# A change to a kernel

A Trainium2 kernel in Tile. Each change is traced through the code before it is run; then its result is given, and at the end why.

## The inputs

From the reference program:

~~~python
D_MODEL = 1024
BATCH = 1
SEQ = 256
DEPTH = 2
HEAD_DIM = 64
N_MIXERS = 4
GROUP_WIDTH = D_MODEL // N_MIXERS
N_HEADS = GROUP_WIDTH // HEAD_DIM
ROPE_THETA = 10000.0
EPS = 1e-6
Q_BLOCK = 128
NEG_INF = -1e30
NSA_CMP_LEN = 32
NSA_CMP_STRIDE = 16
NSA_SLC_LEN = 64
NSA_TOP_N = 16
NSA_WINDOW = 512
NSA_FORCED_LOCAL = 2
DIFF_HALF = HEAD_DIM // 2
MLSTM_CHUNK = 64
MLSTM_CONV = 4
DILATED_PATTERNS = ((128, 1), (512, 4), (2048, 16))
DILATED_PAD = 2048
D_FF = ((8 * D_MODEL + 3 * 256 - 1) // (3 * 256)) * 256
IN_SPLITS = (
    GROUP_WIDTH,
    HEAD_DIM, HEAD_DIM,
    HEAD_DIM, HEAD_DIM,
    HEAD_DIM, HEAD_DIM,
    3 * N_HEADS,
    GROUP_WIDTH, GROUP_WIDTH, GROUP_WIDTH,
    GROUP_WIDTH, GROUP_WIDTH,
    N_HEADS, N_HEADS, GROUP_WIDTH,
    GROUP_WIDTH, GROUP_WIDTH, GROUP_WIDTH,
)
D_IN = sum(IN_SPLITS)
DEPTH_2 = 4
N_MIXERS_2 = 3
N_RET = len(range(0, DEPTH_2, N_MIXERS_2))
N_CF = len(range(1, DEPTH_2, N_MIXERS_2))
RET_HEADS = 4
RET_CHUNK = 128
def setup_inputs(seed=0):
    out = dict(first_inputs(seed))
    for name, value in second_inputs(seed + 1).items():
        if name != "x":
            out[name + "_2"] = value
    return out
def setup_inputs(seed=0):
    import zlib
    import numpy as np
    out = dict(_drawn_inputs(seed))
    spreads = {}
    factors = {'mlstm_norm': 2.957,
     'cf_b_pw1_2': 6.452,
     'cf_b_dw_2': 3.1,
     'cf_ln_b_2': 7.535,
     'cf_b_pw2_2': 4.303}
    for name, (base, spread) in spreads.items():
        noise = np.random.default_rng([zlib.crc32(name.encode()), seed]).standard_normal(out[name].shape)
        drawn = base * np.exp(spread * noise) if base else spread * noise
        out[name] = jnp.asarray(drawn.astype(out[name].dtype))
    for name, factor in factors.items():
        out[name] = (out[name] * factor).astype(out[name].dtype)
    return out
~~~

## The kernel

This version passes the check below. Parts that the changes do not touch are left out, as marked.

~~~python
import math
from collections import deque
from contextlib import ExitStack
import numpy as np
import concourse.bass as bass
import concourse.tile as tile
from concourse import mybir
F32 = mybir.dt.float32
F32R = mybir.dt.float32r
I32 = mybir.dt.int32
AF = mybir.ActivationFunctionType
ALU = mybir.AluOpType
AX = mybir.AxisListType
P = 128
S = 256
D = 1024
NK = D // P
CW = 1024
# ... lines 19 to 21 left out
N_RAW = 6
N_HL = 6
# ... lines 24 to 43 stand in the diff
HD = 64
NEG = -1e30
MAGIC = 0x5F3759DF
EPS = 1e-6
LN_EPS = 1e-5
# ... lines 49 to 52 left out
for _n, _w in (("a_q", 256), ("a_kc", 64), ("a_vc", 64), ("a_ks", 64), ("a_vs", 64), ("a_kw", 64),
               ("a_vw", 64), ("a_g", 12), ("b_q", 256), ("b_k", 256), ("b_v", 256), ("c_u", 256),
# ... lines 55 to 57 left out
def cols(*parts):
    out = []
    for p in parts:
        if isinstance(p, str):
            out.append(_OFF[p])
        else:
            n, a, w = p
            out.append((_OFF[n][0] + a, w))
    return tuple(out)
# ... lines 67 to 122 left out
    at, o = {}, 0
    for n, a in d.items():
        at[n] = (o, a.shape[1])
# ... lines 126 to 137 left out
class Weave:
    def __init__(self):
        self.light, self.inflight, self.heavy = [], [], deque()
# ... lines 141 to 151 left out
    def step(self):
        self.inflight = self._advance(self.inflight)
        room = self.budget
        while self.heavy and self.heavy[0][0] <= room:
# ... lines 156 to 158 left out
        self.light[:] = self._advance(self.light)
class Net:
    def __init__(self, ctx, tc, io):
        self.ctx, self.tc, self.nc, self.io = ctx, tc, tc.nc, io
        self.items = []
        self.chunk, self.pos, self.live = -1, CW, {}
        self.loaded, self.cut, self.raw = 0, 0, {}
# ... lines 166 to 172 stand in the diff
        self.wlo = e(tc.tile_pool(name="wlo", bufs=N_HL))
        self.cst = e(tc.tile_pool(name="cst", bufs=1))
# ... lines 175 to 177 left out
    def load(self, before=()):
# ... lines 179 to 182 left out
        raw = self.wraw.tile([P, CW], F32, name="raw")
        n = max(len(before), 1)
        w = CW // n
        for i in range(n):
            for o, a in before[i:i + 1]:
                self.nc.sync.dma_start(out=o, in_=a)
            self.nc.sync.dma_start(out=raw[:, i * w:i * w + w], in_=self.io["w"][c, :, i * w:i * w + w])
        self.raw[c] = raw
    def split_to(self, piece):
        nc = self.nc
        while self.cut < min(piece, 2 * N_CHUNKS):
            c, s = divmod(self.cut, 2)
            while self.loaded <= c:
                self.load()
            if s == 0:
                self.live[c] = (self.whi.tile([P, CW], F32R, name="hi"), self.wlo.tile([P, CW], F32R, name="lo"))
            hi, lo = self.live[c]
# ... lines 200 to 207 stand in the diff
                while self.loaded < min(c + 1 + N_RAW, N_CHUNKS):
                    self.load()
    def take(self, name, layer, k, colspec):
        n = sum(w for _, w in colspec)
        if self.pos + n > CW:
            self.chunk += 1
            self.pos = 0
            self.live.pop(self.chunk - 1, None)
        self.items.append((self.chunk, self.pos, name, layer, k, colspec))
        self.split_to(2 * self.chunk + (self.pos + n - 1) // PW + 1)
        hi, lo = self.live[self.chunk]
        q = slice(self.pos, self.pos + n)
        self.pos += n
        self.split_to(2 * self.chunk + self.pos // PW + SPLIT_AHEAD)
        return hi[:, q], lo[:, q]
# ... lines 223 to 226 left out
    def g(self, name, dt=F32, i=2):
        return self.gp.tile([P, 512], dt, name=name, tag="g").rearrange("p (i t) -> p i t", i=i)
    def gh(self, name):
        return self.gp.tile([P, 512], F32, name=name, tag="g").rearrange("p (t h d) -> p t h d", t=2, h=4)
    def t(self, shape, name, dt=F32, bufs=1, pool=None):
        return (pool or self.act).tile(list(shape), dt, name=name, tag=name, bufs=bufs)
    @staticmethod
    def steps(n):
        for _ in range(n):
            yield
# ... lines 237 to 242 left out
    def fm_mm(self, out, w, x, start, stop):
        mm = self.nc.tensor.matmul
        mm(out, w[0], x[0], start=start, stop=False, skip_group_check=True)
        mm(out, w[0], x[1], start=False, stop=False, skip_group_check=True)
        mm(out, w[1], x[0], start=False, stop=stop, skip_group_check=True)
# ... lines 248 to 252 left out
    def fm_pair(self, name, layer, specs):
        b = self.bank2("fm")
        for i, sp in enumerate(specs):
            for k in range(NK):
                self.fm_mm(b[:, i, :], self.take(name, layer, k, sp), self.X[k], k == 0, k == NK - 1)
                if k % 4 == 3:
                    yield
        return b
    def fm_first(self, layer, specs):
        bs = [self.bank2("fm") for _ in range(2)]
        mm = self.nc.tensor.matmul
        for k in range(NK):
            hi, lo = self.X[k]
            ws = [self.take(name, layer, k, sp) for name, sp in specs]
            for i, w in enumerate(ws):
                b = bs[i // 2][:, i % 2, :]
                mm(b, w[0], hi, start=k == 0 and i % 2 == 0, stop=False, skip_group_check=True)
                mm(b, w[1], hi, start=False, stop=False, skip_group_check=True)
# ... lines 271 to 277 stand in the diff
        X = self.X
        if n <= 256:
# ... lines 280 to 282 left out
            for k in range(NK):
                ws.append(self.take(name, layer, k, spec))
            for tt in range(2):
                q = slice(tt * P, tt * P + P)
                for k in range(NK):
                    self.tm_mm(outs[tt], ws[k], X[k][0][:, q], X[k][1][:, q], k == 0, k == NK - 1)
                    if k % 4 == 3:
                        yield
        else:
            outs = [self.bank("tm")[:, :n], self.bank("tm")[:, :n]]
            for k in range(NK):
                w = self.take(name, layer, k, spec)
# ... lines 295 to 306 left out
        for _ in range(3):
# ... lines 308 to 313 left out
        for tt in range(2):
# ... lines 315 to 320 left out
    def token_sums(self, b, parts, first, last):
        n = len(parts)
        for i, a in enumerate(parts):
            for tt in range(2):
                self.nc.tensor.matmul(b[tt], a[:, tt * P:tt * P + P], self.ones[:, 0:1],
                                      start=first and i == 0 and tt == 0, stop=last and i == n - 1, skip_group_check=True)
    def row_sums(self, b, parts, first, last):
        for i, a in enumerate(parts):
            self.nc.tensor.matmul(b, self.ones, a, start=first and i == 0, stop=last and i == len(parts) - 1)
# ... lines 330 to 356 left out
    def gain(self, name, i):
        return lambda k: self.vec(name, i + k)
    def split(self, hi, lo, src, g=None):
# ... lines 360 to 366 left out
    def load_consts(self):
# ... lines 368 to 378 left out
        for i, e in enumerate({EPS: 0, LN_EPS: 1}):
# ... lines 380 to 382 left out
        nc.scalar.activation(self.warm, self.ones[:, 0:1], AF.Square)
# ... lines 384 to 387 left out
        self.load()
    def prep(self, j, gain, final=None):
# ... lines 390 to 428 stand in the diff
            v = t[:, 1, :]
            nc.vector.tensor_tensor(v, y1, y1, op=ALU.mult)
            nc.vector.tensor_tensor(v, v, b[:, 1, :], op=ALU.mult)
            self.row_norm(v, D, EPS, rb)
            nc.vector.tensor_tensor(rb, rb, y1, op=ALU.mult)
            self.r = (None, rb)
            yield from self.steps(LAG_X)
            for k in range(NK):
                yield
                xv = self.x[k // 2][:, k % 2, :]
# ... lines 439 to 449 stand in the diff
            d = self.diag(y)
            for _ in range(LAG_COLS[1]):
                yield
            nc.scalar.copy(rb, self.spread(d))
            self.r = (y, rb)
    def have_r(self):
        yield from self.until(lambda: self.r is not None and not self.late)
        y, rb = self.r
        return y, rb, rb[:, None, :].to_broadcast([P, 2, S])
    def acc_banks(self, apart=False):
        return [self.bank2("acc") for _ in range(5 if apart else 4)]
    @staticmethod
    def block(acc, o):
        if o == 7 and len(acc) == 5:
            return acc[4][:, 0, :], True
        return acc[o // 2][:, o % 2, :], o % 2 == 0
    def down(self, acc, name, layer, ks, hs, first, last, done=None):
        for o in range(NK):
            b, opens = self.block(acc, o)
            for k, h in zip(ks, hs):
                self.fm_mm(b, self.take(name, layer, k, ((o * P, P),)), h, first and k == ks[0] and opens, last and k == ks[-1])
            if done:
                done(o)
            if len(ks) > 2 or o % 2:
# ... lines 474 to 480 stand in the diff
                for k, h in zip(ks[2 * half:2 * half + 2], hs[2 * half:2 * half + 2]):
                    self.fm_mm(b, self.take(name, layer, k, ((i * P, P),)), h, first and k == ks[0] and opens, k == ks[3])
# ... lines 483 to 489 left out
    def mlp(self, nb, up, wdown, layer, done, apart=True):
        acc = None
        ks, hs = [], []
        first = True
        for f in range(0, nb, 2):
            hs += yield from up(f)
            ks += [f, f + 1]
            if f >= LAG:
                acc = acc or self.acc_banks(apart)
                yield from self.down(acc, wdown, layer, ks[:2], hs[:2], first, False)
                first = False
                ks, hs = ks[2:], hs[2:]
        yield from self.down_last(acc, wdown, layer, ks, hs, first, done)
    def ffn(self, l):
        nc = self.nc
        ready = []
        def up(f):
# ... lines 507 to 516 stand in the diff
            nc.scalar.activation(t, t, AF.Silu)
            nc.vector.tensor_tensor(t, t, u, op=ALU.mult)
# ... lines 519 to 521 left out
        def done(acc):
            rb2 = self.r[1][:, None, :].to_broadcast([P, 2, S])
            def f(o):
                if o % 2:
                    j = o // 2
                    t = self.g("res")
                    nc.vector.tensor_tensor(t, acc[j], rb2, op=ALU.mult)
                    nc.vector.tensor_tensor(self.x[j], self.x[j], t, op=ALU.add)
                    if l == 0:
                        self.prep(j, self.gain("norm_mix", 8))
                    else:
                        self.prep(j, lambda k: self.gf[:, k:k + 1], self.gain("norm_final", 0))
            return f
        yield from self.mlp(D_FF // P, up, "w_down", l, done, False)
    def mlp2(self, i, done):
        nc = self.nc
        ready = []
        def up(f):
            def sp(q):
                return ((q * P, P),)
# ... lines 542 to 553 left out
        at = self.c1_at
# ... lines 555 to 570 left out
        self.v1 = self.t([P, 2, 4, HD + 1], "v1", pool=pool)
        nc.gpsimd.memset(self.v1, 1.0)
    def late_loads(self):
        for _ in range(LATE):
# ... lines 575 to 579 left out
    def lambdas(self):
# ... lines 581 to 588 left out
        nc.vector.tensor_tensor(self.nlam, sm[:, :, 1], sm[:, :, 0], op=ALU.subtract)
        for l in range(2):
            nc.vector.tensor_scalar(self.nlam[:, l:l + 1], self.nlam[:, l:l + 1], LAM[l], None, op0=ALU.subtract)
# ... lines 592 to 596 left out
    def rope(self, z, n, dim, out):
        nc = self.nc
        cb = self.c("cos" + dim)[:, None, :].to_broadcast([P, n, S])
# ... lines 600 to 606 stand in the diff
        b = yield from self.fm_pair("w_in", l, specs)
        z = self.g(name)
        _, _, rb2 = yield from self.have_r()
        self.nc.vector.tensor_tensor(z, b, rb2, op=ALU.mult)
        return z
# ... lines 612 to 655 left out
    def out_split(self, o, name):
# ... lines 657 to 661 left out
        hi, lo = self.g(name + "_h", F32R), self.g(name + "_l", F32R)
        self.split(hi, lo, b)
        self.mixed.append((int(name[-1]), [(hi[:, f, :], lo[:, f, :]) for f in range(2)]))
    def head_rms(self, h, extra, g):
        nc = self.nc
        sq = self.gh("hr_sq")
        nc.scalar.activation(sq, h, AF.Square)
        v = self.t([P, 8], "hr_v", F32, 2, self.b1)
        nc.vector.reduce_sum(v, sq.rearrange("p t h d -> p (t h) d"), axis=AX.X)
        nc.vector.tensor_scalar(v, v, 1.0 / HD, EPS, op0=ALU.mult, op1=ALU.add)
        y = self.rsqrt(v, 8)
        if extra != 1.0:
            nc.vector.tensor_scalar(y, y, extra, None, op0=ALU.mult)
# ... lines 675 to 681 stand in the diff
        _, _, rb2 = yield from self.have_r()
        nc.vector.tensor_tensor(self.ur[:, :, 3:], cu, rb2, op=ALU.mult)
        qk = []
        for i in range(2):
            a = self.t([P, S], "ml_c%d" % i, F32, 1, p1)
            self.conv(a, self.ur[:, i, :], 4, lambda j: self.vec("conv_w", l * 8 + j * 2 + i), self.vec("conv_b", l * 2 + i))
# ... lines 688 to 697 left out
            s = self.g("ml_qk%d" % i)
            nc.scalar.copy(s, b)
# ... lines 700 to 706 stand in the diff
        nc.vector.tensor_tensor(g, zt[:, :, 0:8], gb[:, None, :].to_broadcast([P, 2, 8]), op=ALU.add)
        ig, fg = g[:, :, 0:4], g[:, :, 4:8]
# ... lines 709 to 713 left out
        nc.vector.scalar_tensor_tensor(lf, fg, 0.0, a, op0=ALU.min, op1=ALU.subtract)
# ... lines 715 to 726 left out
        for tt in range(2):
# ... lines 728 to 737 left out
        for tt in range(2):
# ... lines 739 to 743 left out
        at = {}
# ... lines 745 to 773 left out
        for tt in range(2):
            nc.vector.tensor_copy(den[:, tt, :], o[tt][:, :, HD])
# ... lines 776 to 778 left out
        for tt in range(2):
            nc.vector.tensor_tensor(hh[:, tt], o[tt][:, :, 0:HD], dn[:, tt, :, None].to_broadcast([P, 4, HD]), op=ALU.mult)
        yield
        o_ = ROW["mlstm_norm"] + 256 * l
        g = self.rows[:, o_:o_ + 256].rearrange("p (h d) -> p h d", h=4)[:, None, :, :].to_broadcast([P, 2, 4, HD])
# ... lines 784 to 789 left out
    def nsa_compress(self, zc, box):
        nc, p1 = self.nc, self.b1
# ... lines 792 to 798 stand in the diff
        for w in range(32):
            for i in range(2):
# ... lines 801 to 804 left out
        nc.vector.tensor_copy(self.ccr[:, :, 0:15], b[:, None, 0:15].to_broadcast([P, 4, 15]))
# ... lines 806 to 809 left out
        ks = self.t([P, 16], "ns_ks", F32, 1, p1)
        nc.vector.tensor_copy(ks, b2[:, 0:16])
# ... lines 812 to 814 left out
        box.append(ks)
    def nsa_cmp(self, zq, ksbox, gate, out):
        nc, p1 = self.nc, self.b1
        yield from self.until(lambda: ksbox)
        ks = ksbox[0]
# ... lines 820 to 847 left out
        for tt in range(2):
# ... lines 849 to 853 left out
        for tt in range(2):
# ... lines 855 to 858 left out
    def nsa(self, zkv, zq, zt):
# ... lines 860 to 872 left out
        for br in (1, 2):
            gr = self.group()
            groups.append(gr)
            v = [zt[:, tt, 276 + 64 * (br - 1):340 + 64 * (br - 1)] for tt in range(2)]
# ... lines 877 to 880 left out
        ts = []
        for br in (1, 2):
# ... lines 883 to 887 left out
            for tt in range(2):
                nc.vector.tensor_tensor(t[:, tt], gr["o"][:, tt], rz[:, tt, :, None].to_broadcast([P, 4, HD]), op=ALU.mult)
# ... lines 890 to 896 stand in the diff
        self.out_split(acc, "mix0")
    def nsa_keys(self, zk):
# ... lines 899 to 906 left out
        nc.scalar.copy(kx, b)
# ... lines 908 to 949 left out
    def dilated(self, zq, zk, vt):
# ... lines 951 to 964 left out
        for tt in range(2):
            nc.vector.tensor_tensor(t[:, tt], gr["o"][:, tt], rz[:, tt, :, None].to_broadcast([P, 4, HD]), op=ALU.mult)
        yield
        self.out_split(t.rearrange("p t h d -> p t (h d)"), "mix3")
    def layer1(self, l):
        nc, p1, io = self.nc, self.b1, self.io
        self.l = l
        self.cw = self.t([P, 32, HD], "cw", F32, 1, p1)
        self.cpos = self.t([P, 32], "cpos", F32, 1, p1)
# ... lines 974 to 976 left out
        self.late += [(self.cpos, io["cpos"][l]), (self.cw, io["cw"][l])] + self.late_end
        self.late_end = []
        self.mixed, self.ksbox, self.ns_k = [], [], None
        light = self.weave.light
        light.append(self.late_loads())
# ... lines 982 to 987 stand in the diff
        zkv = self.g("zkv")
        nc.vector.tensor_tensor(zkv, kv, rb2, op=ALU.mult)
        light.append(self.nsa_keys(zkv[:, 1:2, :]))
# ... lines 991 to 996 stand in the diff
            nc.scalar.activation(zt[:, tt, :], t1[tt], AF.Identity, scale=y[:, tt:tt + 1])
        zt_box.append(zt)
# ... lines 999 to 1005 stand in the diff
        for tt in range(2):
            nc.scalar.activation(vt[:, tt, :], t2[tt], AF.Identity, scale=y[:, tt:tt + 1])
        light.append(self.diff(zbq, zbk, vt))
        zdq = yield from self.fm_scaled(l, [cols(("d_q", 0, P)), cols(("d_q", P, P))], "zdq")
        zdk = yield from self.fm_scaled(l, [cols(("d_k", 0, P)), cols(("d_k", P, P))], "zdk")
        light.append(self.dilated(zdq, zdk, vt))
        t3 = yield from self.tm_group("w_in", l, cols("c_o"))
# ... lines 1013 to 1015 left out
        for tt in range(2):
            nc.scalar.activation(co[:, tt, :], t3[tt], AF.Tanh, scale=yh[:, tt:tt + 1])
        co_box.append(co)
        acc = None
# ... lines 1020 to 1024 left out
        for n in range(2):
            yield from self.until(lambda: len(self.mixed) > n)
            yield
            m, hs = self.mixed[n]
            acc = acc or self.acc_banks()
# ... lines 1030 to 1037 left out
        self.f2 = self.t([P, NK], "f2", pool=pool)
        nc.vector.tensor_tensor(self.f2, f, f, op=ALU.mult)
# ... lines 1040 to 1053 left out
        for _ in range(24):
# ... lines 1055 to 1069 left out
        for name, turn, add in (("cos", 0.25, math.pi / 2), ("sin", 0.0, 0.0)):
# ... lines 1071 to 1086 left out
    def ret_head(self, h, j, q, k, v, yn):
        nc, p2, mm = self.nc, self.b2, self.nc.tensor.matmul
# ... lines 1089 to 1093 left out
        a = self.t([P, 384], "rt_a", F32, 2, p2)
        nc.vector.tensor_tensor(a, ab, self.dt[:, h, :], op=ALU.mult)
        yield
        ysb = self.t([P, 4, S], "rt_y", F32, 2, p2)
        sq = [self.g("rt_sq"), self.g("rt_sq")]
        for u in range(2):
# ... lines 1100 to 1102 left out
                mm(b[:, i, :], v[:, 0, c], a[:, 0:S], start=True, stop=False)
                mm(b[:, i, P:S], v[:, 1, c], a[:, S:384], start=False, stop=True)
# ... lines 1105 to 1112 stand in the diff
        self.row_sums(b, [sq[0][:, 0, :]], True, True)
        rs = self.row_norm(b, 512, LN_EPS)
        o = self.t([P, 4, S], "rt_n%d" % h, F32, 1, p2)
        for i in range(4):
            nc.vector.scalar_tensor_tensor(o[:, i, :], ysb[:, i, :], self.vec("gn_g", 16 * j + 4 * h + i), rs, op0=ALU.mult, op1=ALU.mult)
        yn[h] = o
    def retention(self, j, done):
        nc, p2 = self.nc, self.b2
        tr = []
        self.dt = self.t([P, 4, 384], "dt", F32, 1, p2)
        nc.sync.dma_start(out=self.dt.rearrange("p h i -> p (h i)"), in_=self.io["c2"][:, 0:1536])
# ... lines 1124 to 1140 stand in the diff
            return ((base, w),)
        yn, gates, fs = {}, [], iter(range(0, 16, 2))
        for h in range(4):
            if h == 0:
                qb, kb = yield from self.fm_first(j, [("ret_w_in_2", sp(a)) for a in (0, P, D, D + P)])
                vb = yield from self.tm_group("ret_w_in_2", j, sp(2 * D, 512))
                early = []
                for a in (S, D + S)[:RET_PRE]:
                    early.append((yield from self.fm_pair("ret_w_in_2", j, [sp(a), sp(a + P)])))
                _, _, rb2 = yield from self.have_r()
# ... lines 1151 to 1153 left out
            else:
                qb = early.pop(0) if early else (yield from self.fm_pair("ret_w_in_2", j, [sp(S * h), sp(S * h + P)]))
                q = rotary(qb, tr[0], tr[1], "rt_q")
                kb = early.pop(0) if early else (yield from self.fm_pair("ret_w_in_2", j, [sp(D + S * h), sp(D + S * h + P)]))
# ... lines 1158 to 1182 left out
    def conv(self, out, src, taps, w, bias=None):
        for _ in self.conv_steps(out, src, taps, w, bias, taps):
            pass
# ... lines 1186 to 1202 left out
        for _ in range(12):
# ... lines 1204 to 1209 left out
    def conformer(self, j, done):
        nc, p2 = self.nc, self.b2
        mm = nc.tensor.matmul
        cv = [self.t([P, S], "cf_c%d" % c, F32, 1, p2) for c in range(NK)]
        pads = []
        for c in range(NK):
            a = self.t([P, 32 + S], "cf_p%d" % c, F32, 1, p2)
# ... lines 1217 to 1219 left out
        ready, xs = [], {}
        def glu(c, b, rb2):
            t = self.g("ff_t")
            nc.vector.tensor_tensor(t, b, rb2, op=ALU.mult)
            for _ in range(CF_GLU):
                yield
            nc.scalar.activation(t[:, 1, :], t[:, 1, :], AF.Sigmoid, bias=self.vec("b_pw1", 16 * j + 8 + c))
            for _ in range(CF_GLU):
# ... lines 1228 to 1234 stand in the diff
                nc.scalar.dma_start(out=x[:, g, :], in_=src)
            xs[c] = x
        def conv(c):
            yield from self.until(lambda: c in xs)
            b = self.bank("cf")[:, :S]
            x = xs.pop(c)
            for m in range(8):
                for g in range(4):
                    mm(b[32 * g:32 * g + 32, :], self.dg[:, 32 * c + 8 * g + m, :], x[:, g, 4 * m:4 * m + S], start=m == 0, stop=m == 7)
                if m % 4 == 3:
                    yield
            return b
        m0, sq, folded = [], {}, []
        total = [self.t([P, S], "cf_sum%d" % i, F32, 1, p2) for i in range(2)]
        def moments(c, e):
            e.tensor_tensor(cv[c], cv[c], m0[0], op=ALU.subtract)
            sq[c] = pads[c][:, 0:S]
            nc.scalar.activation(sq[c], cv[c], AF.Square)
        def fold(c, e):
            folded.append(c)
            if len(folded) > 1:
                for t, a in zip(total, (cv, sq)):
                    e.tensor_tensor(t, a[folded[0]] if len(folded) == 2 else t, a[c], op=ALU.add)
        def after(c, b):
            nc.scalar.activation(cv[c], b, AF.Identity, bias=self.vec("b_dw", c))
            yield
            if c == 1:
                b = self.bank("cm0")[:, :S]
                for n in range(2):
                    mm(b, self.mean1, cv[n], start=n == 0, stop=n == 1)
                m0.append(self.t([P, S], "cf_m0", F32, 1, p2))
                nc.scalar.activation(m0[0], b, AF.Identity, scale=NK / 2.0)
                yield
            for n in (0, 1) if c == 1 else (c,) if c else ():
                moments(n, nc.vector)
                yield
                fold(n, nc.vector)
# ... lines 1272 to 1291 stand in the diff
        nc.scalar.activation(cv[last], b, AF.Identity, bias=self.vec("b_dw", last))
        moments(last, nc.vector)
        mom = self.bank2("cm")
        for n, parts in enumerate((total, (cv[last], sq[last]))):
# ... lines 1296 to 1302 stand in the diff
        mean = self.t([P, S], "rr_s", F32, 1)
        nc.vector.tensor_scalar(mean, mom[:, 0, :], 1.0 / D, None, op0=ALU.mult)
        nc.vector.tensor_tensor(cv[0], cv[0], mean, op=ALU.subtract)
        y, t = self.row_root(v)
        rs = a
        nc.vector.scalar_tensor_tensor(rs, t, 1.5, y, op0=ALU.add, op1=ALU.mult)
        nc.scalar.activation(self.warm, self.ones[:, 0:1], AF.Silu)
        self.keep_warm(WARM[4])
        hs = []
        for c in range(NK + 1):
            if c < NK:
                if c:
                    nc.vector.tensor_tensor(cv[c], cv[c], mean, op=ALU.subtract)
                nc.vector.tensor_tensor(cv[c], cv[c], rs, op=ALU.mult)
                nc.scalar.activation(cv[c], cv[c], AF.Silu, scale=self.vec("ln_g", c), bias=self.vec("ln_b", c))
                if c % 2 == 0:
                    hi, lo = self.g("cf_h", F32R), self.g("cf_l", F32R)
                hs.append((hi[:, c % 2, :], lo[:, c % 2, :]))
                nc.scalar.copy(hs[c][0], cv[c])
                self.split_to(self.cut + 1)
            if c:
                nc.vector.tensor_tensor(hs[c - 1][1], cv[c - 1], hs[c - 1][0].bitcast(F32), op=ALU.subtract)
# ... lines 1325 to 1339 stand in the diff
        for i in range(4):
            a = self.t([P, 2 + S], "sc_p%d" % i, F32, 1, p2)
            nc.gpsimd.memset(a[:, 0:2], 0.0)
            pads.append(a)
        ready, sq, gate = [], [], []
        def sp(b):
            return ("sc_w_in_2", ((b * P, P),))
        def up(f):
# ... lines 1348 to 1358 stand in the diff
            for i in range(2):
                c = f + i
                b = ready.pop(0)
                t = self.t([P, S], "sc_t", F32, 2, p2)
                pad = pads[c % 4]
                nc.vector.tensor_tensor(t, b[:, 0, :], sq[0], op=ALU.mult)
                nc.vector.tensor_tensor(pad[:, 2:], t, b[:, 1, :], op=ALU.mult)
                self.conv(u[:, i, :], pad, 3, lambda q: self.vec("w_conv", q * 8 + c))
            gb = gate.pop() if gate else (yield from self.fm_pair("sc_w_in_2", j, [sp(f)[1], sp(f + 1)[1]]))
            g = self.g("sc_g")
            nc.vector.tensor_tensor(g, gb, self.r[1][:, None, :].to_broadcast([P, 2, S]), op=ALU.mult)
            nc.vector.tensor_tensor(u, u, g, op=ALU.mult)
            return self.hidden(u)
        yield from self.mlp(NK, up, "sc_w_out_2", j, done)
    def post_norm(self, gi, bias, eps):
# ... lines 1374 to 1380 stand in the diff
                    return
                if o != 7:
                    self.hg.append(self.g("hg"))
                    hq.append(self.g("hq"))
                g, q = self.hg[j], hq[j]
                blocks = [o] if o > 5 else [o - 1, o]
                if bias or o > 5:
                    for i in blocks:
                        nc.scalar.activation(q[:, i % 2, :], self.block(acc, i)[0], AF.Square, bias=self.vec(bias, i) if bias else 0.0)
                else:
                    nc.scalar.activation(q, acc[j], AF.Square)
                for i in blocks:
                    h, gv = self.block(acc, i)[0], self.vec("norm_g", gi + i)
                    if bias:
                        nc.vector.tensor_scalar(g[:, i % 2, :], h, self.vec(bias, i), gv, op0=ALU.add, op1=ALU.mult)
                    else:
                        nc.vector.tensor_scalar(g[:, i % 2, :], h, gv, None, op0=ALU.mult)
                s = hq[0]
                if j < 3:
                    add(q[:, 0, :], q[:, 0, :], q[:, 1, :], op=ALU.add)
                    add(s[:, 0, :], s[:, 0, :], q[:, 0, :] if j else eps(), op=ALU.add)
                if o == 7:
                    self.ss = self.bank("ss")[:, :S]
                    self.row_sums(self.ss, [s[:, 0, :], q[:, 0, :]], True, False)
                    self.keep_warm(WARM[5])
                    self.row_sums(self.ss, [q[:, 1, :]], False, True)
            return f
        return done
    def keep_warm(self, n):
        b = self.bank("warm")
        w = self.live[self.chunk][0]
        for _ in range(n):
            self.nc.tensor.matmul(b[:, :S], w[:, 0:P], w[:, 0:S], start=True, stop=True)
    def post_norm_end(self, gain):
        nc = self.nc
        stt, tt = nc.vector.scalar_tensor_tensor, nc.vector.tensor_tensor
# ... lines 1417 to 1433 stand in the diff
                stt(self.xl[k], blk(k), gain(k), self.xh[k].bitcast(F32), op0=ALU.mult, op1=ALU.subtract)
        def rest(j):
            if gain:
                self.square(j)
# ... lines 1438 to 1462 stand in the diff
    def root(self, v, scale=1.0):
        nc = self.nc
# ... lines 1465 to 1473 left out
    def layer2(self, i):
# ... lines 1475 to 1484 left out
        self.post_norm_end(self.gain("norm_g", (4 * i + 2) * 8))
        if i == 0:
            self.cfpool = self.tc.tile_pool(name="cfd", bufs=1)
            self.weave.light.append(self.diag_taps(self.cfpool.__enter__()))
# ... lines 1489 to 1496 stand in the diff
        self.post_norm_end(self.gain("norm_g", (4 * i + 4) * 8) if i < 3 else None)
    def main(self):
        tc = self.tc
        with tc.tile_pool(name="b1", bufs=1) as pool:
            self.load_block1(pool)
            for j in range(4):
                self.prep(j, self.gain("norm_mix", 0))
                self.split_to(j + 1)
# ... lines 1505 to 1507 left out
        with tc.tile_pool(name="b2", bufs=1) as pool:
            self.weave.light.append(self.load_block2(pool))
# ... lines 1510 to 1518 left out
        for _ in net.main():
# ... lines 1520 to 1530 left out
def small(inputs):
# ... lines 1532 to 1541 left out
    cpos = g["nsa_cmp_pos"].transpose(0, 1, 3, 2).reshape(2, P, 32)
# ... lines 1543 to 1551 left out
def kernel(**inputs):
# ... lines 1553 to 1557 left out
    c1_at, _ = _layout(c1)
# ... lines 1559 to 1572 left out
~~~

## The check

Each version is built for the chip and then run in the instruction-level simulator with its race detector on. The run must end, and the outputs must be finite and agree with the reference within bounds. A version can fail by a data race, a semaphore race, a deadlock, NaN or inf, wrong values, a read of memory that it has not written, or a refusal by the build. The simulator fills memory that was never written with NaN and refuses most reads of bytes that still belong to an earlier tile. Tile gives a tile its slot at its first write; tiles of one tag take their slots in the order in which the code first writes them, while other ready work may be reordered; a deadlock over slots is found when the kernel is built.

## Change 1, to the kernel above

~~~diff
--- before.py
+++ after.py
@@ -24,20 +24,22 @@
 SPLIT_AHEAD = 8
 CF_GLU = 1
 CF_U = 284
-LAG_COLS = (8, 3)
-LAG_ROWS = 9
+CF_LAG = 5
+CF_X = 4
+CF_ROWS = 5
+LAG_COLS = ((2, 9), 4)
+LAG_ROWS = (6, 17)
+PRE = 20
 WARM1 = (0, 10, 0, 0)
-RET_PRE = 1
+RET_PRE = 2
 BUDGET = 3
 HEAD = (2, 1)
 DIFF = (1, 1, 1)
 LAG_HEAD = 2
-LAG_FINAL = 8
+LAG_FINAL = (2, 16)
 LAG_X = 10
 WARM = (20, 14, 0, 14, 8, 0)
-AHEAD = 2
 LATE = 4
-LO_POOL = True
 LAG = 4
 D_FF = 2816
 D_FF2 = 4096
@@ -166,7 +168,6 @@
         self.weave = Weave()
         self.late = []
         self.lo_engine = self.nc.vector
-        self.share = False
         e = ctx.enter_context
         self.wraw = e(tc.tile_pool(name="wraw", bufs=N_RAW))
         self.whi = e(tc.tile_pool(name="whi", bufs=N_HL))
@@ -200,8 +201,7 @@
             q = slice(s * PW, s * PW + PW)
             raw = self.raw[c][:, q]
             nc.scalar.copy(hi[:, q], raw)
-            e = nc.gpsimd if self.share and s else self.lo_engine
-            e.tensor_tensor(lo[:, q], raw, hi[:, q].bitcast(F32), op=ALU.subtract)
+            self.lo_engine.tensor_tensor(lo[:, q], raw, hi[:, q].bitcast(F32), op=ALU.subtract)
             self.cut += 1
             if s:
                 del self.raw[c]
@@ -271,7 +271,6 @@
             for i, w in enumerate(ws):
                 mm(bs[i // 2][:, i % 2, :], w[0], lo, start=False, stop=k == NK - 1, skip_group_check=True)
             yield
-        self.share = False
         return bs
     def tm_group(self, name, layer, spec):
         n = sum(w for _, w in spec)
@@ -390,39 +389,55 @@
         nc = self.nc
         for k in (2 * j, 2 * j + 1):
             self.split(self.xh[k], self.xl[k], self.x[j][:, k % 2, :], gain(k))
-        self.square(j, final)
+        self.square(j)
+        if not final and j > 1:
+            self.add_square(j - 1)
         if j == 3:
             self.r = None
             self.weave.light.append(self.stat(final, False))
-    def square(self, j, final=None):
-        nc = self.nc
+    def square(self, j):
         q = self.g("sq")
+        self.sqs = [q] if j == 0 else self.sqs + [q]
         if j == 0:
-            self.sq = q
-        nc.scalar.activation(q, self.x[j], AF.Square)
+            self.added = 0
+        self.nc.scalar.activation(q, self.x[j], AF.Square)
+    def add_square(self, j):
+        self.nc.vector.tensor_tensor(self.sqs[0], self.sqs[0], self.sqs[j], op=ALU.add)
+        self.added = j
+    def add_squares(self, final):
+        nc, q = self.nc, self.sqs
+        add = nc.vector.tensor_tensor
         if final:
-            if j == 0:
-                self.sq2 = self.g("sq2")[:, 0, :]
-            for i in range(2):
-                f = self.f2[:, 2 * j + i:2 * j + i + 1]
-                if i + j == 0:
-                    nc.vector.tensor_scalar(self.sq2, q[:, i, :], f, None, op0=ALU.mult)
-                else:
-                    nc.vector.scalar_tensor_tensor(self.sq2, q[:, i, :], f, self.sq2, op0=ALU.mult, op1=ALU.add)
-        s = self.sq
-        add = nc.gpsimd.tensor_tensor
-        if j:
-            add(s, s, q, op=ALU.add)
-        if j == 3:
-            add(s[:, 0, :], s[:, 0, :], s[:, 1, :], op=ALU.add)
+            t = self.g("sq2")[:, 0, :]
+            for j in range(4):
+                for i in range(2):
+                    f = self.f2[:, 2 * j + i:2 * j + i + 1]
+                    if i + j == 0:
+                        nc.vector.tensor_scalar(t, q[j][:, i, :], f, None, op0=ALU.mult)
+                    else:
+                        nc.vector.scalar_tensor_tensor(t, q[j][:, i, :], f, t, op0=ALU.mult, op1=ALU.add)
+                yield
+            self.sq2 = t
+        for j in range(self.added + 1, 4):
+            self.add_square(j)
+            yield
+        self.sq = q[0][:, 0, :]
+        add(self.sq, self.sq, q[0][:, 1, :], op=ALU.add)
+        self.sqs = []
+        yield
     def stat(self, final, root):
         nc = self.nc
-        for _ in range(LAG_FINAL if final else LAG_ROWS if root else LAG_COLS[0]):
-            yield
+        add_at, sum_at = LAG_FINAL if final else LAG_ROWS if root else LAG_COLS[0]
+        yield from self.steps(add_at)
+        n = 0
+        for _ in self.add_squares(final):
+            n += 1
+            yield
+        yield from self.steps(sum_at - add_at - n)
         rb = self.t([P, S], "rb", F32, 2)
         if final:
             b = self.bank2("ss")
-            self.row_sums(b[:, 0, :], [self.sq[:, 0, :]], True, True)
+            self.row_sums(b[:, 0, :], [self.sq], True, True)
             self.row_sums(b[:, 1, :], [self.sq2], True, True)
             t = self.g("y1")
             y1 = self.row_norm(b[:, 0, :], D, EPS, t[:, 0, :])
@@ -439,11 +454,11 @@
                 nc.vector.scalar_tensor_tensor(xv, xv, final(k), y1, op0=ALU.mult, op1=ALU.mult)
         elif root:
             b = self.bank("ss")[:, :S]
-            self.row_sums(b, [self.sq[:, 0, :]], True, True)
+            self.row_sums(b, [self.sq], True, True)
             self.r = (None, self.row_norm(b, D, EPS, rb))
         else:
             b = self.bank("ss")[:, 0:2]
-            self.token_sums([b[:, 0:1], b[:, 1:2]], [self.sq[:, 0, :]], True, True)
+            self.token_sums([b[:, 0:1], b[:, 1:2]], [self.sq], True, True)
             v = self.t([P, 2], "v2", F32, 2)
             nc.vector.tensor_scalar(v, b, 1.0 / D, EPS, op0=ALU.mult, op1=ALU.add)
             y = self.rsqrt(v, 2)
@@ -474,7 +489,6 @@
                 yield
     def down_last(self, acc, name, layer, ks, hs, first, done):
         f = done(acc)
-        self.share = LO_POOL and len(acc) == 4
         for half, o in ((0, 0), (0, 2), (1, 0), (0, 4), (1, 2), (1, 4), (0, 6), (1, 6)):
             for i in range(o, o + 2):
                 b, opens = self.block(acc, i)
@@ -507,10 +521,11 @@
             sp = [((f * P, P),), ((f * P + P, P),)]
             if f == 0:
                 g, u = yield from self.fm_first(l, (("w_gate", sp[0]), ("w_gate", sp[1]), ("w_up", sp[0]), ("w_up", sp[1])))
-                ready.append((yield from self.fm_pair("w_gate", l, [((q * P, P),) for q in (2, 3)])))
+                for n, a in (("w_gate", 2), ("w_up", 2)):
+                    ready.append((yield from self.fm_pair(n, l, [((q * P, P),) for q in (a, a + 1)])))
             else:
-                g = ready.pop() if ready else (yield from self.fm_pair("w_gate", l, sp))
-                u = yield from self.fm_pair("w_up", l, sp)
+                g = ready.pop(0) if ready else (yield from self.fm_pair("w_gate", l, sp))
+                u = ready.pop(0) if ready else (yield from self.fm_pair("w_up", l, sp))
             _, _, rb2 = yield from self.have_r()
             t = self.g("ff_t")
             nc.vector.tensor_tensor(t, g, rb2, op=ALU.mult)
@@ -600,7 +615,7 @@
         sb = self.c("sin" + dim)[:, None, :].to_broadcast([P, n, S])
         b = self.rope_swap(z, n, dim)
         t = self.g("rope_t")[:, :n, :]
-        nc.gpsimd.tensor_tensor(out, z, cb, op=ALU.mult)
+        nc.vector.tensor_tensor(out, z, cb, op=ALU.mult)
         nc.vector.tensor_tensor(t, b, sb, op=ALU.mult)
         nc.vector.tensor_tensor(out, out, t, op=ALU.add)
     def fm_scaled(self, l, specs, name):
@@ -675,7 +690,7 @@
         o = self.gh("hr_o")
         nc.vector.tensor_tensor(o.rearrange("p t h d -> p (t h) d"), h.rearrange("p t h d -> p (t h) d"),
                                 y[:, :, None].to_broadcast([P, 8, HD]), op=ALU.mult)
-        nc.gpsimd.tensor_tensor(o, o, g, op=ALU.mult)
+        nc.vector.tensor_tensor(o, o, g, op=ALU.mult)
         return o.rearrange("p t h d -> p t (h d)")
     def mlstm(self, cu, zt_box, co_box):
         nc, p1, l, mm = self.nc, self.b1, self.l, self.nc.tensor.matmul
@@ -700,7 +715,7 @@
             qk.append(s)
         yield from self.until(lambda: zt_box)
         zt = zt_box[0]
-        nc.gpsimd.tensor_copy(self.v1[:, :, :, 0:HD], zt[:, :, 20:276].rearrange("p t (h d) -> p t h d", h=4))
+        nc.scalar.copy(self.v1[:, :, :, 0:HD], zt[:, :, 20:276].rearrange("p t (h d) -> p t h d", h=4))
         o_ = ROW["gate_b"] + 8 * l
         gb = self.rows[:, o_:o_ + 8]
         g = self.t([P, 2, 8], "ml_g", F32, 1, p1)
@@ -792,7 +807,7 @@
         e = self.t([P, 32, 15], "ns_e", F32, 1, p1)
         zz = zc.rearrange("p (n l) -> p l n", l=16)
         for a, n0 in ((0, 0), (16, 1)):
-            nc.gpsimd.tensor_tensor(e[:, a:a + 16, :], zz[:, :, n0:n0 + 15], self.cpos[:, a:a + 16, None].to_broadcast([P, 16, 15]), op=ALU.add)
+            nc.vector.tensor_tensor(e[:, a:a + 16, :], zz[:, :, n0:n0 + 15], self.cpos[:, a:a + 16, None].to_broadcast([P, 16, 15]), op=ALU.add)
         yield
         yield
         b = self.bank("nc")
@@ -890,7 +905,7 @@
             ts.append(t.rearrange("p t h d -> p t (h d)"))
         yield from self.until(lambda: ocbox)
         acc = ocbox[0]
-        nc.gpsimd.tensor_tensor(acc, acc, ts[0], op=ALU.add)
+        nc.vector.tensor_tensor(acc, acc, ts[0], op=ALU.add)
         nc.vector.tensor_tensor(acc, acc, ts[1], op=ALU.add)
         yield
         yield
@@ -982,6 +997,7 @@
         cu, kv = yield from self.fm_first(l, [("w_in", cols(("c_u", 0, P))), ("w_in", cols(("c_u", P, P))),
                                               ("w_in", cols("a_kc", "a_vc")), ("w_in", cols("a_ks", "a_kw"))])
         qb = yield from self.fm_pair("w_in", l, [cols(("a_q", 0, P)), cols(("a_q", P, P))])
+        bq = yield from self.fm_pair("w_in", l, [cols(("b_q", 0, P)), cols(("b_q", P, P))])
         y, rb, rb2 = yield from self.have_r()
         zt_box, co_box = [], []
         light.append(self.mlstm(cu, zt_box, co_box))
@@ -991,6 +1007,8 @@
         light.append(self.nsa_compress(zkv[:, 0, :], self.ksbox))
         zq = self.g("zq")
         nc.vector.tensor_tensor(zq, qb, rb2, op=ALU.mult)
+        zbq = self.g("zbq")
+        nc.vector.tensor_tensor(zbq, bq, rb2, op=ALU.mult)
         t1 = yield from self.tm_group("w_in", l, cols("c_i", "c_f", "a_g", "c_v", "a_vs", "a_vw"))
         zt = self.t([P, 2, 404], "zt", F32, 1, p1)
         for tt in range(2):
@@ -999,7 +1017,6 @@
         light.append(self.nsa(zkv, zq, zt))
         if l == 0:
             self.lambdas()
-        zbq = yield from self.fm_scaled(l, [cols(("b_q", 0, P)), cols(("b_q", P, P))], "zbq")
         zbk = yield from self.fm_scaled(l, [cols(("b_k", 0, P)), cols(("b_k", P, P))], "zbk")
         t2 = yield from self.tm_group("w_in", l, cols("b_v", "d_v"))
         vt = self.t([P, 2, 512], "vt", F32, 1, p1)
@@ -1105,8 +1122,8 @@
             nc.scalar.copy(ysb[:, 2 * u:2 * u + 2, :], b)
             nc.scalar.activation(sq[u], b, AF.Square)
             yield
-        nc.gpsimd.tensor_tensor(sq[0], sq[0], sq[1], op=ALU.add)
-        nc.gpsimd.tensor_tensor(sq[0][:, 0, :], sq[0][:, 0, :], sq[0][:, 1, :], op=ALU.add)
+        nc.vector.tensor_tensor(sq[0], sq[0], sq[1], op=ALU.add)
+        nc.vector.tensor_tensor(sq[0][:, 0, :], sq[0][:, 0, :], sq[0][:, 1, :], op=ALU.add)
         for _ in range(LAG_HEAD):
             yield
         b = self.bank("ss")[:, :S]
@@ -1124,17 +1141,17 @@
         def tables():
             rb = self.r[1]
             rr = self.t([P, S], "rr", F32, 1, p2)
-            nc.gpsimd.tensor_tensor(rr, rb, rb, op=ALU.mult)
+            nc.vector.tensor_tensor(rr, rb, rb, op=ALU.mult)
             for n, f in (("q", rb), ("k", rr)):
                 for c, a in zip("cs", self.trig):
                     m = self.t([P, S], "tr_" + n + c, F32, 1, p2)
-                    nc.gpsimd.tensor_tensor(m, a, f, op=ALU.mult)
+                    nc.vector.tensor_tensor(m, a, f, op=ALU.mult)
                     tr.append(m)
         def rotary(b, c, s, name):
             u, w, o = self.g("rt_u"), self.g("rt_w"), self.g(name)
             nc.vector.tensor_tensor(u, b, c[:, None, :].to_broadcast([P, 2, S]), op=ALU.mult)
             nc.vector.tensor_tensor(w, b, s[:, None, :].to_broadcast([P, 2, S]), op=ALU.mult)
-            nc.gpsimd.tensor_tensor(o[:, 0, :], u[:, 0, :], w[:, 1, :], op=ALU.subtract)
+            nc.vector.tensor_tensor(o[:, 0, :], u[:, 0, :], w[:, 1, :], op=ALU.subtract)
             nc.vector.tensor_tensor(o[:, 1, :], u[:, 1, :], w[:, 0, :], op=ALU.add)
             return o
         def sp(base, w=P):
@@ -1228,7 +1245,7 @@
                 yield
             nc.vector.scalar_tensor_tensor(pads[c][:, 30:30 + S], t[:, 0, :], self.vec("b_pw1", 16 * j + c), t[:, 1, :], op0=ALU.add, op1=ALU.mult)
             yield
-            x = self.t([P, 4, CF_U], "cf_x", F32, 3, p2)
+            x = self.t([P, 4, CF_U], "cf_x", F32, CF_X, p2)
             for g in range(4):
                 a = pads[c][32 * g:32 * g + 32, 0:CF_U]
                 src = bass.AP(tensor=a.tensor, offset=a.offset, ap=[a.ap[0], [1, 4], [1, CF_U]])
@@ -1272,20 +1289,22 @@
         def sp(b):
             return ("cf_w_pw1_2", ((b * P, P),))
         light = self.weave.light
-        for c in range(NK + 3):
+        begun = 0
+        for c in range(NK + CF_LAG):
             if c == 0:
                 ready.extend((yield from self.fm_first(j, [sp(0), sp(8), sp(1), sp(9)])))
             elif 1 < c < NK:
                 ready.append((yield from self.fm_pair("cf_w_pw1_2", j, [sp(c)[1], sp(8 + c)[1]])))
-            if c > 1:
+            if c > 3:
                 _, _, rb2 = yield from self.have_r()
-                while ready:
-                    light.append(glu(c - len(ready) + 1, ready.pop(0), rb2))
-            if 2 < c:
-                b = yield from conv(c - 3)
-                if c - 3 < NK - 1:
-                    light.append(after(c - 3, b))
-            if c == NK + 1:
+            if CF_LAG <= c:
+                b = yield from conv(c - CF_LAG)
+                if c - CF_LAG < NK - 1:
+                    light.append(after(c - CF_LAG, b))
+            while c > 3 and ready and begun < CF_X + max(0, c - CF_LAG + 1):
+                light.append(glu(begun, ready.pop(0), rb2))
+                begun += 1
+            if c == NK + CF_LAG - 2:
                 self.want_sqrt()
         last = NK - 1
         yield from self.until(lambda: len(folded) == last)
@@ -1296,7 +1315,7 @@
             for i, a in enumerate(parts):
                 mm(mom[:, i, :], self.ones, a, start=n == 0 and i == 0, stop=n == 1, skip_group_check=True)
         self.keep_warm(WARM[3])
-        v, a = self.t([P, S], "rr_v", F32, 1), self.t([P, S], "cf_a", F32, 1, p2)
+        v, a = self.t([P, S], "rr_v", F32, 1), self.t([P, S], "cf_m0", F32, 1, p2)
         nc.scalar.activation(a, mom[:, 0, :], AF.Square, scale=1.0 / D)
         nc.vector.tensor_scalar(v, mom[:, 1, :], 1.0 / D, LN_EPS, op0=ALU.mult, op1=ALU.add)
         nc.vector.tensor_tensor(v, v, a, op=ALU.subtract)
@@ -1325,15 +1344,18 @@
         self.want_sqrt()
         acc = self.acc_banks(True)
         f = done(acc)
-        for os in ((0, 1, 2, 3), (4, 5), (6,), (7,)):
-            for k in range(NK):
-                for o in os:
-                    b, opens = self.block(acc, o)
-                    self.fm_mm(b, self.take("cf_w_pw2_2", j, k, ((o * P, P),)), hs[k], k == 0 and opens, k == NK - 1)
-                if len(os) > 1 or k % 4 == 3:
+        for k in range(CF_ROWS):
+            for o in range(NK):
+                b, opens = self.block(acc, o)
+                self.fm_mm(b, self.take("cf_w_pw2_2", j, k, ((o * P, P),)), hs[k], k == 0 and opens, False)
+                if o % 4 == 3:
                     yield
-            for o in os:
-                f(o)
+        for o in range(NK):
+            b, _ = self.block(acc, o)
+            for k in range(CF_ROWS, NK):
+                self.fm_mm(b, self.take("cf_w_pw2_2", j, k, ((o * P, P),)), hs[k], False, k == NK - 1)
+            yield
+            f(o)
     def short_conv(self, j, done):
         nc, p2 = self.nc, self.b2
         pads = []
@@ -1348,11 +1370,13 @@
             if f == 0:
                 ready.extend((yield from self.fm_first(j, [sp(8), sp(16), sp(9), sp(17)])))
                 gate.append((yield from self.fm_pair("sc_w_in_2", j, [sp(f)[1], sp(f + 1)[1]])))
+                for c in (2, 3):
+                    ready.append((yield from self.fm_pair("sc_w_in_2", j, [sp(8 + c)[1], sp(16 + c)[1]])))
                 _, rb, _ = yield from self.have_r()
                 rr = self.t([P, S], "rr", F32, 1, p2)
-                nc.gpsimd.tensor_tensor(rr, rb, rb, op=ALU.mult)
+                nc.vector.tensor_tensor(rr, rb, rb, op=ALU.mult)
                 sq.append(rr)
-            else:
+            elif f > 2:
                 for c in (f, f + 1):
                     ready.append((yield from self.fm_pair("sc_w_in_2", j, [sp(8 + c)[1], sp(16 + c)[1]])))
             u = self.g("sc_u")
@@ -1374,7 +1398,7 @@
         nc = self.nc
         def done(acc):
             self.hg, hq = [], []
-            add = nc.gpsimd.tensor_tensor
+            add = nc.vector.tensor_tensor
             def f(o):
                 j = o // 2
                 if o < 6 and o % 2 == 0:
@@ -1417,17 +1441,13 @@
         self.keep_warm(WARM[0])
         y, a = self.row_root(self.ss, 1.0 / D)
         h, x = self.hg, self.x
-        for i in range(2):
-            nc.gpsimd.tensor_tensor(h[0][:, i, :], h[0][:, i, :], y, op=ALU.mult)
         rs = self.t([P, S], "rr_s", F32, 1)
         rs2 = rs[:, None, :].to_broadcast([P, 2, S])
-        lo = self.lo_engine
-        self.lo_engine = nc.gpsimd
-        self.split_to(self.cut + AHEAD)
+        stt(rs, a, 1.5, y, op0=ALU.add, op1=ALU.mult)
         def blk(k):
             return x[k // 2][:, k % 2, :]
-        def hi(*ks):
-            for k in ks if gain else ():
+        def hi(k):
+            if gain:
                 nc.scalar.activation(self.xh[k], blk(k), AF.Identity, scale=gain(k))
         def low(k):
             if gain:
@@ -1438,25 +1458,20 @@
             else:
                 nc.sync.dma_start(out=self.out[:, 2 * j:2 * j + 2, :], in_=x[j])
         for i in range(2):
-            stt(h[0][:, i, :], a, 1.5, h[0][:, i, :], op0=ALU.add, op1=ALU.mult)
+            tt(h[0][:, i, :], h[0][:, i, :], rs, op=ALU.mult)
             tt(blk(i), blk(i), h[0][:, i, :], op=ALU.add)
             hi(i)
-        stt(rs, a, 1.5, y, op0=ALU.add, op1=ALU.mult)
         for j in range(4):
             n = j + 1
-            add = nc.gpsimd.tensor_tensor if n == 3 and not gain else tt
+            if n < 4:
+                tt(h[n], h[n], rs2, op=ALU.mult)
             low(2 * j)
             if n < 4:
-                add(h[n], h[n], rs2, op=ALU.mult)
+                tt(x[n], x[n], h[n], op=ALU.add)
+                hi(2 * n)
+                hi(2 * n + 1)
             low(2 * j + 1)
-            if n < 4:
-                add(x[n], x[n], h[n], op=ALU.add)
-                hi(2 * n)
             rest(j)
-            if n < 4:
-                hi(2 * n + 1)
-                self.split_to(self.cut + 1)
-        self.lo_engine = lo
         if gain:
             self.r = None
             self.weave.light.append(self.stat(None, True))
@@ -1489,8 +1504,7 @@
         def factors():
             yield from self.until(lambda: self.r is not None)
             e, v = self.eps4, self.v
-            nc.gpsimd.tensor_tensor(e, v, v, op=ALU.mult)
-            nc.gpsimd.tensor_scalar(e, e, EPS * NK, None, op0=ALU.mult)
+            nc.vector.scalar_tensor_tensor(e, v, EPS * NK, v, op0=ALU.mult, op1=ALU.mult)
             self.want_sqrt()
         self.weave.light.append(factors())
         yield from self.mlp2(i, self.post_norm((4 * i + 3) * 8, None, lambda: self.eps4))
~~~

### Trace

1. Hunks in order.
 - Constants: `LAG_COLS[0]`, `LAG_ROWS` and `LAG_FINAL` become pairs. `RET_PRE` is 2. `CF_LAG`, `CF_X`, `CF_ROWS` and `PRE` are new. `AHEAD` and `LO_POOL` go.
 - `share` goes, so `lo` is always written by `lo_engine`.
 - `square`, `add_square`, `add_squares`, `stat`: four "sq" tiles (tag "g") are held in `self.sqs`.
 - `ffn`: one more PSUM pair is made ahead.
 - Gpsimd work moves to vector: rope, head_rms, compress, nsa, ret_head, tables, rotary. The `v1` copy moves to scalar.
 - `layer1`: `bq` is computed before `have_r`.
 - Conformer: the convolution lags by 5, `cf_x` has 4 slots, `cf_m0` replaces `cf_a`, and the output product is reordered.
 - `short_conv`: channels 2 and 3 are made ahead.
 - `post_norm_end`: rescheduled on vector. `factors`: one fused operation.

2. Names. Do any printed readers of removed names remain? `AHEAD` was read in `split_to(self.cut + AHEAD)`, which goes; `LO_POOL` and `share` readers go too. `range(LAG_COLS[1])` is now `range(4)`, an integer. `PRE` has no printed reader. Left-out lines are not judged.

3. Sums of squares, column case. `prep(0)` sets `added = 0` and `sqs=[q0]`. `prep(2)` calls `add_square(1)` and `prep(3)` calls `add_square(2)`, so `added` is 2. Two steps later `range(3, 4)` adds q3 once, then the halves of q0 are folded: n = 2, and 9-2-2 = 5 more steps follow. Row case: `post_norm_end` calls `square(j)` only, so `range(1, 4)` adds 1, 2 and 3: n = 4, 17-6-4 = 7. Each square enters exactly once.

4. Final case. Does sq2 read q0 after it was summed into? `prep` skips adding when `final` is set, and `add_squares` finishes all eight weighted terms before its first `add_square`. The first term uses `tensor_scalar`, so t is written before it is read. n = 4+3+1 = 8, and 16-2-8 = 6. `self.sq` is already the [P, S] slice, and the readers no longer index it a second time.

5. Could a new `square(0)` reset `sqs` while a stat is pending? The next layer's products end only after `have_r`, which needs `self.r` set at the end of stat; `mlp2` does not call it, and there only its number of steps, far above the 17 of `LAG_ROWS`, keeps the two apart. `prep(3)` and `post_norm_end` set `self.r = None` before adding the stat. Closed.

6. Slots of tag "g"; the count is left out. In the earlier conformer 8 `cf_h`/`cf_l` tiles stayed live until o=7's products, while in the code hg0 to hg3, hq0 and hq3 are written at or before f(6). In code order that is 14 tiles, but it is no lower bound: the writes are on scalar and vector and can wait for a slot while the tensor engine runs o=7's products. The new final norm holds four sq, sq2 and y1, six in all. In `post_norm_end` sq0 is first written when h[0] is already consumed. The new conformer order finishes with hs[0..4] before any f(o), so its peak falls. `zbq` adds one long-lived tile in `layer1`; an exact total there cannot be formed.

7. `ffn`. f=0 uses fm_first's g and u. `ready` is [gate 2-3, up 2-3]; at f=2 the two `pop(0)` calls give gate, then up. At f=4 the list is empty and both come from `fm_pair`. Four banks are held before `have_r`.

8. `layer1` banks: cu, kv, qb, bq are four, then "ss" and the spread bank. The earlier layer's acc banks have been read by then. Retention: qb, kb, two tm banks and two early are six; the norm's "ss" makes seven of eight. The h=1 branch pops q then k, matching (S, D+S). If the banks are divided by tag on left-out lines, that split cannot be tested here.

9. Conformer loop. c=0 gives channels 0 and 1; c=2, 3, 4 append three: five banks. At c=4, begun < 4 starts glu 0 to 3. At c=5 conv(0) is issued, then the limit is 5 and glu(4) starts; c=6 starts 5, c=7 starts 6, c=8 starts 7. c=12 runs conv(7) and leaves `b` for the tail. Does glu(4) need an x slot whose reader comes later? Its slot is that of x0, read by conv(0)'s matmuls, already issued. conv(1) at c=6 waits for xs[1], whose glu began at c=4. No cycle.

10. `cf_m0` reuse. The new tile needs the old one's last read behind it. Readers are `moments(c)`: channels 0 to 6 precede `len(folded) == last`, and `moments(last, ...)` is called before `a` is made. `m0` is not read again. Tile orders the reuse. Space changes by 4544 B for x less 1024 B for `cf_a`, 3520 B; the pool total is not formable.

11. Output product. k=0 opens o=0, 2, 4, 6 and also 7, in its own bank. o=1 has start=False in the bank o=0 opened: the Trainium skill's PSUM page says a matmul without first_mm overwrites where the bit is clear. Nothing opens those banks again. k=1..4 accumulate; the second loop does k=5, 6, 7 per o and then f(o). f(0) returns, f(1) reads blocks 0 and 1 when both are done, and f(6) and f(7) read their own banks. Every k is covered once, and `take` records the new order in `items`.

12. `short_conv`. `ready` has channels 0 to 3; f=0 pops 0 and 1, f=2 skips the build and pops 2 and 3, f=4 builds 4 and 5. Channel names and pads `c % 4` match.

13. `post_norm_end`. rs = (a+1.5)·y comes first, then h[0]·rs equals the old product. j=0 scales h[1], adds it and writes xh[2], xh[3]; `low(k)` always follows `hi(k)`; j=3 only does low(6), low(7) and rest(3). With no gain, each x[j] is final before its DMA. The dropped `split_to` calls are covered by `take`, which splits what it returns.

14. Engine moves. The `v1` copy is SBUF to SBUF with three free dims, and its gpsimd memset is ordered by tile tracking. The rotary and head_rms operands are F32 in SBUF. `factors` gives (v·EPS·NK)·v, the same value.

15. No fault was found. The riskiest new access is the fourth-slot x rotation with glu ahead, closed by `begun < CF_X + max(0, c - CF_LAG + 1)` after conv. What remains is the unseen slot, bank and space counts, which could yield a deadlock or a refusal. The forecast is a pass.

Verdict before the run: it passes the check (chance of passing: 83 in 100).

### Result

The version passed the check. It also gave the right result on a Trainium2 chip.

## Why change 1 passed

A near version deadlocked:

~~~text
DeadlockException: Deadlock detected!
Tile cf_x_13783 (needed by I-13784, InstDMACopy from kernel.py::1251) is waiting for a slot of tag 'cf_x' (without tag= or offset=, a tile's tag is its name) of pool 'mix1' (bufs=3); all of that tag's slots are held by cf_x_13628, cf_x_13633, cf_x_13707.
Tile raw_13815 (needed by I-13816, InstDMACopy from kernel.py::189) is waiting for a slot of tag 'raw' (without tag= or offset=, a tile's tag is its name) of pool 'wraw' (bufs=6); all of that tag's slots are held by raw_13523, raw_13566, raw_13608, raw_13668, raw_13702, raw_13778.
If the tiles on a line above must be live at the same time, raise bufs= for their tag or give some of them another tag.
[cut]
~~~

From that version to this one:

~~~diff
--- before.py
+++ after.py
@@ -25,5 +25,6 @@
 CF_GLU = 1
 CF_U = 284
-CF_LAG = 6
+CF_LAG = 5
+CF_X = 4
 CF_ROWS = 5
 LAG_COLS = ((2, 9), 4)
@@ -1245,5 +1246,5 @@
             nc.vector.scalar_tensor_tensor(pads[c][:, 30:30 + S], t[:, 0, :], self.vec("b_pw1", 16 * j + c), t[:, 1, :], op0=ALU.add, op1=ALU.mult)
             yield
-            x = self.t([P, 4, CF_U], "cf_x", F32, 3, p2)
+            x = self.t([P, 4, CF_U], "cf_x", F32, CF_X, p2)
             for g in range(4):
                 a = pads[c][32 * g:32 * g + 32, 0:CF_U]
@@ -1289,4 +1290,5 @@
             return ("cf_w_pw1_2", ((b * P, P),))
         light = self.weave.light
+        begun = 0
         for c in range(NK + CF_LAG):
             if c == 0:
@@ -1296,10 +1298,11 @@
             if c > 3:
                 _, _, rb2 = yield from self.have_r()
-                while ready:
-                    light.append(glu(min(c, NK - 1) - len(ready) + 1, ready.pop(0), rb2))
             if CF_LAG <= c:
                 b = yield from conv(c - CF_LAG)
                 if c - CF_LAG < NK - 1:
                     light.append(after(c - CF_LAG, b))
+            while c > 3 and ready and begun < CF_X + max(0, c - CF_LAG + 1):
+                light.append(glu(begun, ready.pop(0), rb2))
+                begun += 1
             if c == NK + CF_LAG - 2:
                 self.want_sqrt()
@@ -1313,5 +1316,5 @@
                 mm(mom[:, i, :], self.ones, a, start=n == 0 and i == 0, stop=n == 1, skip_group_check=True)
         self.keep_warm(WARM[3])
-        v, a = self.t([P, S], "rr_v", F32, 1), self.t([P, S], "cf_a", F32, 1, p2)
+        v, a = self.t([P, S], "rr_v", F32, 1), self.t([P, S], "cf_m0", F32, 1, p2)
         nc.scalar.activation(a, mom[:, 0, :], AF.Square, scale=1.0 / D)
         nc.vector.tensor_scalar(v, mom[:, 1, :], 1.0 / D, LN_EPS, op0=ALU.mult, op1=ALU.add)
~~~

The easiest place to break is the reuse of `cf_x` slots. A slot is freed only by the matmuls of `conv(c)`, and `glu` writes the tile with four `nc.scalar.dma_start` calls.

The near version had three slots and `CF_LAG = 6`. At c=4 its `while ready:` started five glus, 0 to 4. `conv(0)` came only at c=6, after the `fm_pair` of c=5. The message shows `cf_x_13783` waiting while three `cf_x` tiles hold every slot; by the ids the waiting tile is likely channel 6's. `raw_13815` waits too. The likely link is the scalar queue: the blocked DMA sits ahead of `nc.scalar.copy(hi[:, q], raw)`, which must run before `raw` can be freed, and ahead of `after(1)`'s write of `cv[1]`, which feeds the `cm0` products that precede `conv(3)`.

Here `begun < CF_X + max(0, c - CF_LAG + 1)` admits four glus at c=4 for four slots. It admits glu 4 only at c=5, below `b = yield from conv(c - CF_LAG)`, so the readers of channel 0's tile are already issued. Each later trip adds one glu after one conv, up to glu 7 at c=8.

The deciding rule comes from the message and the code: a tile needs a free slot of its tag, and a slot's last reader must not lie behind the write that waits for it.

The trace in hindsight. The forecast was right. Step 9 decided it: its counts for glus, slots and convs hold, though it leaves out the scalar queue that ties `cf_x` to `raw`.

Step 6 is false in "four sq, sq2 and y1, six in all". `add_squares` ends its reads of the last three squares before `t = self.g("y1")`, and the two `row_sums` that read q0 and sq2 last are also issued before it, so y1 joins at most q0 and sq2, three tiles. The peak of that norm is five: four squares and sq2.

Steps 6, 8 and 10 left open the "g" slots, the bank split by tag and the pool total, all on left-out lines. The pass settles that they fit.

To carry over. When a change makes a producer run further ahead of its consumer, count for each trip the tiles written against the tag's `bufs` and the consumers already issued. Check also whether the write that would wait shares a queue with work the consumer needs.
